# A change to a kernel

A Trainium2 kernel in Tile for eight cores. Each change is traced through the code before it is run; then its result is given, and at the end why.

## The inputs

From the reference program:

~~~python
D_MODEL = 1024
BATCH = 1
SEQ = 512
DEPTH = 2
DEC_BATCH = 1
DEC_SEQ = 1024
PAST_LEN = 128
HEAD_DIM = 64
A_HEADS = 8
A_KV_HEADS = 2
A_GROUP = A_HEADS // A_KV_HEADS
WINDOW = 128
BLOCK = 128
N_BUCKETS = 32
MAX_DIST = 128
B_HEADS = 4
B_NOPE = 64
B_ROPE = 32
B_V = 64
Q_RANK = 192
KV_RANK = 128
ROPE_THETA = 10000.0
Q_BLOCK = 128
C_HEADS = 4
GRID_W = 64
KH_MAX = 8
KW = 16
A_W = A_HEADS * HEAD_DIM
A_KV_W = A_KV_HEADS * HEAD_DIM
B_W = B_HEADS * B_V
C_W = C_HEADS * HEAD_DIM
MIX_W = A_W + B_W + C_W
IN_SIZES = (A_W, A_KV_W, A_KV_W, A_W,
            Q_RANK, KV_RANK, B_ROPE, B_W,
            C_W, C_W, C_W, C_W)
IN_W = sum(IN_SIZES)
DEEPNORM_ALPHA = (2 * DEPTH) ** 0.25
DEEPNORM_BETA = (8 * DEPTH) ** -0.25
LN_EPS = 1e-5
RMS_EPS = 1e-6
NEG = -1e30
kernel_name = 'hybrid_parallel_heads_encoder'
_drawn_inputs = setup_float32
def setup_float32(seed: int = 0) -> dict:
    key = jax.random.key(0)
    ks = jax.random.split(key, 20)
    f32 = jnp.float32
    nrm = lambda k, shape: jax.random.normal(k, shape, dtype=f32)
    col_scale = jnp.concatenate([
        jnp.full((n,), DEEPNORM_BETA if i in (2, 10) else 1.0, dtype=f32)
        for i, n in enumerate(IN_SIZES)])
    return {
        'x_prompt': nrm(ks[0], (BATCH, SEQ, D_MODEL)),
        'x_sample': nrm(ks[1], (DEC_BATCH, DEC_SEQ, D_MODEL)),
        'ln_in_g': 1.0 + 0.02 * nrm(ks[2], (D_MODEL,)),
        'ln_in_b': 0.02 * nrm(ks[3], (D_MODEL,)),
        't5_table': 0.1 * nrm(ks[4], (N_BUCKETS, A_HEADS)),
        'w_in': nrm(ks[5], (DEPTH, D_MODEL, IN_W)) * (D_MODEL ** -0.5) * col_scale,
        'w_uq': nrm(ks[6], (DEPTH, Q_RANK, B_HEADS * (B_NOPE + B_ROPE))) * (Q_RANK ** -0.5),
        'q_norm_g': 1.0 + 0.02 * nrm(ks[7], (DEPTH, Q_RANK)),
        'kv_norm_g': 1.0 + 0.02 * nrm(ks[8], (DEPTH, KV_RANK)),
        'w_uk': nrm(ks[9], (DEPTH, KV_RANK, B_HEADS * B_NOPE)) * (KV_RANK ** -0.5),
        'w_uv': nrm(ks[10], (DEPTH, KV_RANK, B_HEADS * B_V)) * (KV_RANK ** -0.5) * DEEPNORM_BETA,
        'sink': 0.5 * nrm(ks[11], (DEPTH, A_HEADS)),
        'rpb': 0.1 * nrm(ks[12], (DEPTH, C_HEADS, 2 * KH_MAX - 1, 2 * KW - 1)),
        'w_out': nrm(ks[13], (DEPTH, MIX_W, D_MODEL)) * (MIX_W ** -0.5) * DEEPNORM_BETA,
        'ln_g': 1.0 + 0.02 * nrm(ks[14], (DEPTH, D_MODEL)),
        'ln_b': 0.02 * nrm(ks[15], (DEPTH, D_MODEL)),
    }
def setup_float32(seed=0):
    import zlib
    import numpy as np
    out = dict(_drawn_inputs(seed))
    spreads = {}
    factors = {'ln_in_g': 2.79,
     'ln_in_b': 2.975,
     't5_table': 8.0,
     'w_uq': 7.892,
     'q_norm_g': 8.0,
     'kv_norm_g': 8.0,
     'w_uk': 8.0,
     'w_uv': 6.987,
     'sink': 64.0,
     'rpb': 8.0,
     'w_out': 3.045}
    for name, (base, spread) in spreads.items():
        noise = np.random.default_rng([zlib.crc32(name.encode()), seed]).standard_normal(out[name].shape)
        drawn = base * np.exp(spread * noise) if base else spread * noise
        out[name] = __import__('jax').numpy.asarray(drawn.astype(out[name].dtype))
    for name, factor in factors.items():
        out[name] = (out[name] * factor).astype(out[name].dtype)
    return out
def setup_inputs():
    return {k: jnp.asarray(v).astype(jnp.bfloat16) for k, v in setup_float32(0).items()}
~~~

## The kernel

This version passes the check below. Parts that the changes do not touch are left out, as marked.

~~~python
import math
import numpy as np
import concourse.bass as bass
from concourse import mybir
F32 = mybir.dt.float32
F16 = mybir.dt.float16
BF16 = mybir.dt.bfloat16
ALU = mybir.AluOpType
ACT = mybir.ActivationFunctionType
AX = mybir.AxisListType
NEG = -1e30
DEPTH = 2
ALPHA = (2 * DEPTH) ** 0.25
LN_EPS = 1e-5
RMS_EPS = 1e-6
SCALE_B = 96.0 ** -0.5
GROUPS = [list(range(8))]
# ... lines 18 to 27 left out
def _consts():
# ... lines 29 to 50 left out
    for i in range(8):
        st = 2 * min(max(i - 2, 0), 3)
# ... lines 53 to 61 left out
def kernel(tc, ins, outs):
# ... lines 63 to 72 left out
    pid = nc.partition_id()
# ... lines 74 to 78 left out
    V, S, P, T = nc.vector, nc.scalar, nc.gpsimd, nc.tensor
    I32 = mybir.dt.int32
    RB = "R p f -> S p R f"
# ... lines 82 to 90 left out
    ):
        def mm():
            return psM.tile([128, 512], F32, name="mm")
        def load(name, shape, dt, src, eng=nc.sync, pool=None, **kw):
            t = (pool or cp).tile(shape, dt, name=name, **kw)
            eng.dma_start(out=t[:], in_=src)
            return t
        xin = {}
        for n, m, _ in TOK:
            src = ins["x_sample" if n == "s" else "x_prompt"]
            xin[n] = load(f"xin_{n}", [m, 1024], BF16, src[0, :, :], pool=wp, tag={"s": "cvw", "p": "ckp"}[n])
        gb = wp.tile([54, 128], BF16, name="gb")
        V.memset(gb[:], 0.0)
        pack = load("pack", [128, 896], BF16, d_pack[:, :], nc.scalar)
        idbf, flipA, flipP, maskCp = pack[:, 0:128], pack[:, 128:256], pack[:, 256:384], pack[:, 384:896]
        for r0, ap, eng in (
            (0, ins["ln_in_g"][:].rearrange("(k p) -> k p", p=128), nc.scalar),
            (8, ins["ln_in_b"][:].rearrange("(k p) -> k p", p=128), nc.scalar),
            (16, ins["ln_g"][:, :].rearrange("l (k p) -> (l k) p", p=128), nc.gpsimd),
            (32, ins["ln_b"][:, :].rearrange("l (k p) -> (l k) p", p=128), nc.gpsimd),
            (48, ins["kv_norm_g"][:, :], nc.gpsimd),
            (50, ins["q_norm_g"][:, 0:128], nc.gpsimd),
        ):
            eng.dma_start(out=gb[r0:r0 + ap.shape[0], :], in_=ap)
        nc.gpsimd.dma_start(out=gb[52:54, 0:64], in_=ins["q_norm_g"][:, 128:192])
        chunks = {"kv": (512, 768), "ckv": (2144, 2656), "b": (1280, 1888), "q": (0, 512), "cq": (1888, 2144), "ag": (768, 1280), "cg": (2656, 2912)}
        def load_win(l, names, w):
            wsrc = ins["w_in"][l, :, :].rearrange("(k p) c -> p k c", p=128)
            for nme in names:
                a, b = chunks[nme]
                t = wpn.tile([128, 8, b - a], BF16, name=f"w_{nme}")
                nc.sync.dma_start(out=t[:], in_=wsrc[:, :, a:b])
                w[nme] = (t, a)
            return w
        def load_wout(l):
            r = []
            for j, nme in enumerate(("q", "ag")):
                t = wpn.tile([128, 8, 512], BF16, name=f"w_{nme}")
# ... lines 129 to 135 stand in the diff
        t5oh = load("t5oh", [33, 1024], BF16, d_t5oh[:, :], nc.gpsimd, wp, tag="Q1")
        rpn = wp.tile([24, 8, 64], BF16, name="rpn", tag="kw")
        V.memset(rpn[:], 0.0)
        nc.gpsimd.dma_start(out=rpn[4:19, :, 0:31], in_=ins["rpb"][:, :, :, :].rearrange("l h r c -> r (l h) c"))
# ... lines 140 to 150 stand in the diff
        id32 = cp.tile([128, 128], F32, name="id32")
        V.tensor_copy(id32[:], idbf)
        id16 = cp.tile([128, 128], F16, name="id16")
        V.tensor_copy(id16[:], idbf)
        wuqr, wukd = [], []
        def permute_w(l):
            wr = cp.tile([128, 2, 2, 4, 32], BF16, name=f"wuqr{l}")
            for k, kk in ((0, 128), (1, 64)):
                wv_ = wuqs[0:kk, k, l, :].rearrange("p (h d) -> p h d", h=4)
                P.tensor_copy(wr[0:kk, k, 0, :, :], wv_[:, :, 64:96])
                P.tensor_copy(wr[0:kk, k, 1, :, 0:16], wv_[:, :, 80:96])
                P.tensor_copy(wr[0:kk, k, 1, :, 16:32], wv_[:, :, 64:80])
            wuqr.append(wr)
            wd = cp.tile([128, 4, 2, 64], BF16, name=f"wukd{l}")
            for e in range(2):
                P.tensor_copy(wd[:, :, e, :], wks[:, l, :].rearrange("p (h d) -> p h d", h=4))
# ... lines 167 to 175 left out
        def rsqrt(r, v, iv, av):
            c = 0.703952253
            V.tensor_single_scalar(iv, v.bitcast(I32), 1, op=ALU.logical_shift_right)
            V.tensor_scalar(r.bitcast(I32), iv, -1.0, float(0x5F1FFFF9), op0=ALU.mult, op1=ALU.add)
            for a, b, m in ((-c, 2.38924456 * c, 1), (-0.5, 1.5, 1)):
                V.tensor_tensor(av, r, r, op=ALU.mult)
                V.scalar_tensor_tensor(av, av, a, v, op0=ALU.mult, op1=ALU.mult)
                V.scalar_tensor_tensor(r, av, b, r, op0=ALU.add, op1=ALU.mult)
        def spread(ps_ap, colS, colP, p0):
            T.transpose(ps_ap[:, 0:128], colS.to_broadcast([128, 128]), id32[:])
            T.transpose(ps_ap[:, 128:192], colP[p0:p0 + 64, :].to_broadcast([64, 128]), id32[p0:p0 + 64, p0:p0 + 64])
        def colzero(ps):
            T.matmul(ps[:, 0:4], id32[:], zero4[:], start=True, stop=False)
        def colsum(ps, c, src, k, one, stop=False):
            T.matmul(ps[:, c:c + 1], src[0:k, 0:128], one[0:k, :], start=False, stop=False)
            T.matmul(ps[:, c + 1:c + 2], src[0:k, 64:192], one[0:k, :], start=False, stop=stop)
        gbT = cp.tile([128, 54], F32, name="gbT")
        x = cp.tile([128, 8, 192], F32, name="x")
        gcol = {-1: (0, 8), 0: (16, 32), 1: (24, 40)}
        xt = {}
# ... lines 196 to 202 stand in the diff
                for o, m, a in src(j):
                    V.tensor_tensor(t[:, :, o:o + m], a, R[:, None, o:o + m].to_broadcast([128, 2, m]), op=ALU.mult)
# ... lines 205 to 219 stand in the diff
            T.transpose(pts[:, k * 128:(k + 1) * 128], xin["s"][:, k * 128:(k + 1) * 128], idbf)
        for k in range(8):
            T.transpose(ptp[:, k * 64:(k + 1) * 64], xin["p"][:, k * 128:(k + 1) * 128], idbf[0:64, 0:64])
        T.transpose(ptp[:, 512:528], gb[0:16, :], idbf[0:16, 0:16])
        mv = sp.tile([128, 2, 2], F32, name="ln_mv")
        V.memset(mv[:], 1.0)
        for z, (n, m, _) in enumerate(TOK):
            st = sp.tile([128, 2, 6], F32, name="ln_st")
            for i in range(2):
                V.bn_stats(out=st[0:m, i, :], in_=xin[n][:, i * 512:(i + 1) * 512])
            V.bn_aggr(out=mv[0:m, z, :], in_=st[0:m, :, :].rearrange("p a b -> p (a b)"))
        V.tensor_copy(gbT[:, 0:16], ptp[:, 512:528])
        r4 = sp.tile([128, 4], F32, name="ln_r4")
        rv = sp.tile([128, 2], F32, name="ln_v2")
        ri = sp.tile([128, 4], I32, name="rs_i")
        ra = sp.tile([128, 4], F32, name="rs_a")
        V.tensor_scalar_add(rv[:], mv[:, :, 1], LN_EPS)
        rsqrt(r4[:, 0:2], rv[:], ri[:, 0:2], ra[:, 0:2])
        V.scalar_tensor_tensor(r4[:, 2:4], mv[:, :, 0], -1.0, r4[:, 0:2], op0=ALU.mult, op1=ALU.mult)
# ... lines 239 to 245 stand in the diff
            (0, 128, pts[:, 2 * j * 128:(2 * j + 2) * 128].rearrange("p (k t) -> p k t", k=2)),
            (128, 64, ptp[:, 2 * j * 64:(2 * j + 2) * 64].rearrange("p (k t) -> p k t", k=2))), rn[:, 0, :], rn[:, 1, :])
        def late_consts():
            pt = psT.tile([128, 1024], BF16, name="tp")
            T.transpose(pt[:, 0:54], gb[:], idbf[0:54, 0:54])
            V.tensor_copy(gbT[:, 16:54], pt[:, 16:54])
            V.tensor_scalar_mul(gbT[:, 50:54], gbT[:, 50:54], SCALE_B)
# ... lines 253 to 256 left out
        def t5_vectors():
            v5 = wp.tile([8, 1024], BF16, name="v5", tag="Q2")
            for i in range(2):
                ps = mm()
                T.matmul(ps[0:8, :], t5[:], t5oh[:, i * 512:(i + 1) * 512], start=True, stop=True)
                V.tensor_copy(v5[:, i * 512:(i + 1) * 512], ps[0:8, :])
            d5 = dp.tile([8, 1024], BF16, name="d5")
            nc.sync.dma_start(out=d5[:, :], in_=v5[:])
            b5 = d5[:, :]
            nc.sync.dma_start(out=biasA[:, :, 0:384], in_=skew(b5, uA * 128 + (256 - 127), 128, 8, 1024, 384))
            for e in range(2):
                nc.sync.dma_start(out=biasAp[e * 64:(e + 1) * 64, :, 0:320], in_=skew(b5, uP * 64 + (256 - 63 + e * 1024), 64, 4, 2048, 320))
# ... lines 269 to 284 left out
        def flips_A():
            for h in range(8):
                flip(flipA, biasA[:, h, 0:384], 384)
            for h in range(4):
                flip(flipP, biasAp[:, h, 0:320], 320)
        def flips_C():
            for h in range(4):
                for c in range(2):
                    flip(flipA, biasC[:, h, c * 320:(c + 1) * 320], 320, maskC[:, c * 320:(c + 1) * 320])
            for b in range(2):
                flip(flipP, biasCp[:, b, :], 512, maskCp)
        cnt = [0]
        def evac(out, in_):
            cnt[0] += 1
            (S.copy if cnt[0] % 3 else V.tensor_copy)(out, in_)
        for l in range(DEPTH):
            WD = win0 if l == 0 else load_win(l, chunks, {})
            hp = l == 0
            xh, xl = xt["h"], xt["l"]
            def W(k, a, b):
                for t, c0 in WD.values():
                    if c0 <= a and b <= c0 + t.shape[2]:
                        return t[:, k, a - c0:b - c0]
                raise KeyError((a, b))
            if l == 0:
                load_win(0, ("ag", "cg"), win0)
            permute_w(l)
            wb = WD["b"][0]
            wmix = wp.tile([128, 8, 128], BF16, name="wmix", tag="ckw")
            P.tensor_copy(wmix[:, :, 0:64], wb[:, :, 128:192])
            P.tensor_copy(wmix[:, :, 64:96], wb[:, :, 320:352])
            P.tensor_copy(wmix[:, :, 96:112], wb[:, :, 336:352])
            P.tensor_copy(wmix[:, :, 112:128], wb[:, :, 320:336])
            def projT(ps_ap, lhs_of_k, hl=False):
                for k in range(8):
                    T.matmul(ps_ap, lhs_of_k(k), xh[:, k, :], start=k == 0, stop=k == 7 and not hl)
                    if hl:
                        T.matmul(ps_ap, lhs_of_k(k), xl[:, k, :], start=False, stop=k == 7)
            snd1 = wp.tile([128, 960], F16, name="snd1")
            nv = 512 if hp else 256
            g1 = wp.tile([128, 8, 960], F16, name="g1")
            sndp = wp.tile([64, 384 + nv], F16, name="sndp")
# ... lines 327 to 371 stand in the diff
            colsum(st, 0, sq[:, 1, :], 64, ocol[192])
            colsum(st, 2, sq[:, 2, :], 128, ocol[128], True)
            vv = sp.tile([128, 4], F32, name="rms_v")
            V.tensor_scalar_add(vv[:], st[:, 0:4], RMS_EPS)
            rr = sp.tile([128, 4], F32, name="rms_r")
# ... lines 377 to 400 stand in the diff
            V.tensor_tensor(krt[64:96, 0, :], pB[64:96, :], rope[64:96, 0, :], op=ALU.mult)
            V.tensor_tensor(krt[64:96, 1, :], pB[96:128, :], rope[96:128, 1, :], op=ALU.mult)
# ... lines 403 to 419 stand in the diff
                    for j, c in enumerate((ch, cl)):
                        T.matmul(ps[:, (h - h0) * 192:(h - h0 + 1) * 192], wukd[l][:, h, :, :], c[:, 2, :], start=j == 0, stop=j == 1)
                pv = ps[:, 0:384].rearrange("p (h t) -> p h t", h=2)
                S.copy(X1[:, h0:h0 + 2, :], pv)
                V.tensor_tensor(X2[0:64, h0:h0 + 2, :], pv[0:64], X1[0:64, h0:h0 + 2, :], op=ALU.subtract)
            for n, m, o in TOK:
                ps = mm()
                for j, c in enumerate((ch, cl)):
                    T.matmul(ps[0:m, 0:256], c[:, 2, o:o + m], wuvs[:, l, :], start=j == 0, stop=j == 1)
                dst = snd2[:, 1536:1536 + nv] if n == "s" else sndp[:, 384:384 + nv]
                S.copy(dst[:, 0:256], ps[0:m, 0:256])
                if hp:
                    V.tensor_tensor(dst[:, 256:512], ps[0:m, 0:256], dst[:, 0:256], op=ALU.subtract)
            with tc.collective(replica_groups=GROUPS, shared_outs=[g2[:], gp[0:64]], sems=2) as cc:
                inc2 = cc.remote_dma_broadcast_einops(gp[0:64], sndp[:], remote_sem=cc.sems[1], repeat=RB)
# ... lines 435 to 440 stand in the diff
            ps = mm()
            for j in range(2):
                for i, (k, kk, c) in enumerate(kcs):
                    for e in range(2):
                        h = 2 * j + e
                        T.matmul(ps[e * 64:(e + 1) * 64, j * 192:(j + 1) * 192], wuqs[0:kk, k, l, h * 96:h * 96 + 64], c[0:kk, k, :], start=i == 0, stop=i == 3)
            pv = ps[:, 0:384].rearrange("p (j t) -> p j t", j=2)
            qt = wp.tile([128, 2, 192], F16, name="qt")
            S.copy(qt[:], pv)
            V.tensor_tensor(Q1[64:128, 0::2, :], pv[0:64], qt[0:64], op=ALU.subtract)
            V.tensor_tensor(Q1[64:128, 1::2, :], pv[64:128], qt[64:128], op=ALU.subtract)
            for q_ in (Q1, Q2):
                for e in range(2):
                    P.tensor_copy(q_[0:64, e::2, :], qt[e * 64:(e + 1) * 64])
            ps = mm()
            for z in range(2):
                for i, (k, kk, c) in enumerate(kcs):
                    T.matmul(ps[:, z * 192:(z + 1) * 192], wuqr[l][0:kk, k, z, :, :], c[0:kk, k, :], start=i == 0, stop=i == 3)
            qrt = wp.tile([128, 2, 192], F32, name="qrt")
            V.tensor_tensor(qrt[:], ps[:, 0:384].rearrange("p (z t) -> p z t", z=2), rope[:], op=ALU.mult)
            for h in range(4):
# ... lines 462 to 485 stand in the diff
            vw = wp.tile([128, 3, 128], F16, name="vw")
            V.tensor_copy(vw[:], g1[:, bass.ds(sA, 3), 576:704])
            ckw = wp.tile([128, 2, 5, 128], F16, name="ckw")
            for b in range(2):
                V.tensor_copy(ckw[:, b, :, :], g1[:, bass.ds(sP, 5), 192 + b * 192:320 + b * 192])
            cvw = wp.tile([128, 5, 256], F16, name="cvw")
            P.tensor_copy(cvw[:], g1[:, bass.ds(sP, 5), 704:960])
            kwp = wp.tile([128, 321], F16, name="kwp")
            V.tensor_copy(kwp[:, 0:320].rearrange("p (s t) -> p s t", s=5), g1[:, bass.ds(sP, 5), 128:192])
            V.memset(kwp[:, 320:321], 0.0)
            ckp = wp.tile([128, 2, 8, 64], F16, name="ckp")
            for b in range(2):
                P.tensor_copy(ckp[:, b, :, :], g1[:, :, 192 + b * 192 + 128:192 + b * 192 + 192])
            vwp = wp.tile([128, 3, 128], F16, name="vwp")
            def move_p():
# ... lines 501 to 503 left out
            og = wp.tile([128, 10, 192], F16, name="og")
            def prob(w):
                return wp.tile([128, 1024], F16, name="pr", bufs=3)
            def smax(ps_ap, bias_ap, nm, den, pr_ap, w):
                if bias_ap is not None:
                    V.tensor_tensor_reduce(out=ps_ap, in0=ps_ap, in1=bias_ap, scale=1.0, scalar=-NEG, op0=ALU.add, op1=ALU.min, accum_out=nm)
                    S.activation(pr_ap, ps_ap, ACT.Exp, bias=nm, scale=-1.0, accum_out=den)
                else:
                    V.tensor_reduce(out=nm, in_=ps_ap, axis=AX.X, op=ALU.max, negate=True)
                    S.activation(pr_ap, ps_ap, ACT.Exp, bias=nm, scale=1.0, accum_out=den)
# ... lines 514 to 519 left out
            def cols():
                return [sp.tile([128, 2], F32, name=k, bufs=4) for k in ("nm", "den")]
            def transposes(u, chunks_):
                pt = psT.tile([128, 1024], F16, name="tp")
# ... lines 524 to 533 left out
            def done(po, c0, nb, sl):
                w = sl.stop - sl.start
                pv = po[:, 0:nb * w].rearrange("p (c t) -> p c t", c=nb)
                if c0 == 4:
                    t = wp.tile([128, 384], F32, name="tmp", bufs=3)
# ... lines 539 to 547 left out
            units = []
# ... lines 549 to 551 left out
                    u["ps"] = ps = psS.tile([128, 2, 512], F32, name="S")
# ... lines 553 to 581 left out
                    u["ps"] = ps = psS.tile([128, 1024], F32, name="S")
# ... lines 583 to 610 left out
                    u["ps"] = ps = psS.tile([128, 1024], F32, name="S")
# ... lines 612 to 635 left out
                    u["ps"] = ps = psS.tile([128, 1024], F32, name="S")
# ... lines 637 to 657 left out
            def b_unit(h):
                u = {}
                def s1():
                    u["ps"] = ps = psS.tile([128, 1024], F32, name="S")
                    for j, q_ in enumerate((Q1, Q2)):
                        for c in range(2):
                            T.matmul(ps[:, c * 512:(c + 1) * 512], q_[:, h, sS], g2[:, c * 4:c * 4 + 4, j * 768 + h * 192:j * 768 + h * 192 + 128], start=j == 0, stop=j == 1)
                def s2():
                    nm, den = cols()
                    u["pr"] = pr = prob(0)
                    smax(u["ps"][:], None, nm[:, 0:1], den[:, 0:1], pr[:], 1024)
                    scale_rows([pr[:]], den, 1)
                def s3():
                    transposes(u, [(i * 128, i * 128 + 128) for i in range(8)])
                def s4():
                    if h == 0:
                        acc["B"] = mm()
                    if h % 2 == 0:
                        acc["pT"] = u["pT"]
                        return
                    po = acc["B"]
                    for i in range(8):
                        for j in range(nhl):
                            for e, pT in enumerate((acc["pT"], u["pT"])):
                                hh = h - 1 + e
                                T.matmul(po[e * 64:(e + 1) * 64, (h // 2) * 128:(h // 2) * 128 + 128],
                                         g2[:, i, 1536 + j * 256 + hh * 64:1600 + j * 256 + hh * 64], pT[:, i, :],
                                         start=i == 0 and j == 0, stop=i == 7 and j == nhl - 1)
                    if h == 3:
                        done(po, 4, 2, sS)
                return s1, s2, s3, s4
            def bp_unit(t):
                u = {}
                def s1():
                    u["ps"] = ps = psS.tile([128, 1024], F32, name="S")
                    for j, q_ in enumerate((Q1, Q2)):
                        for e in range(2):
                            h = 2 * t + e
                            T.matmul(ps[e * 64:(e + 1) * 64, 0:512], q_[:, h, sQ], g2[:, :, j * 768 + h * 192 + 128:j * 768 + h * 192 + 192], start=j == 0, stop=j == 1)
                def s2():
                    nm, den = cols()
                    u["pr"] = pr = prob(0)
                    smax(u["ps"][:, 0:512], None, nm[:, 0:1], den[:, 0:1], pr[:, 0:512], 512)
                    scale_rows([pr[:, 0:512]], den, 1)
                def s3():
                    transposes(u, [(i * 128, i * 128 + 128) for i in range(4)])
                def s4():
                    if t == 0:
                        acc["Bp"] = mm()
                    po = acc["Bp"]
                    for i in range(4):
                        for j in range(nhl):
                            for e in range(2):
                                h = 2 * t + e
                                T.matmul(po[e * 64:(e + 1) * 64, t * 64:(t + 1) * 64], gp[:, 2 * i, 384 + j * 256 + h * 64:448 + j * 256 + h * 64],
                                         u["pT"][:, i, e * 64:(e + 1) * 64], start=i == 0 and j == 0, stop=i == 3 and j == nhl - 1)
# ... lines 714 to 737 stand in the diff
            seq = [(c, c) for c in range(8)] + ([(8, 4), (9, 5)] if hp else [])
            def stats(j, q):
                for i in range(2):
                    for z, a in ((0, x[:, 2 * j + i, :]), (1, q[:, i * 192:(i + 1) * 192])):
                        T.matmul(stt[:, z, 0:192], ones[:], a, start=j == 0 and i == 0, stop=j == 3 and i == 1)
            prev = None
            for j in range(4):
                ps = mm()
                for i in range(2):
                    d = 2 * j + i
                    for q, (a, c) in enumerate(seq):
                        T.matmul(ps[:, i * 192:(i + 1) * 192], WO[d // 4][:, c, (d % 4) * 128:(d % 4) * 128 + 128], og[:, a, :], start=q == 0, stop=q == len(seq) - 1)
                if prev is not None:
                    stats(*prev)
                yv = x[:, 2 * j:2 * j + 2, :].rearrange("p c t -> p (c t)")
                V.scalar_tensor_tensor(yv, yv, ALPHA, ps[:, 0:384], op0=ALU.mult, op1=ALU.add)
                t = wp.tile([128, 384], F32, name="tmp", bufs=3)
# ... lines 755 to 761 stand in the diff
            S.copy(mean[:], stt[:, 0, 0:192])
            S.activation(m2[:, 1, :], stt[:, 0, 0:192], ACT.Square)
            V.scalar_tensor_tensor(m2[:, 0, :], stt[:, 1, 0:192], LN_EPS, m2[:, 1, :], op0=ALU.add, op1=ALU.subtract)
# ... lines 765 to 791 stand in the diff
~~~

## The check

Each version is built for the chip and then run in the instruction-level simulator with its race detector on. The run must end, and the outputs must be finite and agree with the reference within bounds. A version can fail by a data race, a semaphore race, a deadlock, NaN or inf, wrong values, a read of memory that it has not written, or a refusal by the build. The simulator fills memory that was never written with NaN and refuses most reads of bytes that still belong to an earlier tile. Tile gives a tile its slot at its first write; tiles of one tag take their slots in the order in which the code first writes them, while other ready work may be reordered; a deadlock over slots is found when the kernel is built. The race detector takes semaphore waits and drains, with what follows from them, as order. Queue order serves between TensorE's matmuls and transposes, except in the row-tile case below; on another engine it does not order a compute instruction's write after an earlier compute instruction's read, whatever the distance. It also counts as data races, when nothing orders them, two engines on one PSUM bank and 32-partition quadrant, reads included; two matmuls from different row tiles of one tiling mode into one bank and quadrant; and two Pool instructions in which different Q7 cores both read or both write the same 16 partitions, the cores being counted from each operand's start partition. A wait on an engine's compute instruction covers its earlier compute instructions. Most reads of SBUF or PSUM bytes last written under another tensor's name are refused, padding included.

## Change 1, to the kernel above

~~~diff
--- before.py
+++ after.py
@@ -129,7 +129,7 @@
                 nc.sync.dma_start(out=t[:], in_=ins["w_out"][l, :, j * 512:(j + 1) * 512].rearrange("(k p) c -> p k c", p=128))
                 r.append(t)
             return r
-        win0 = load_win(0, ("kv", "ckv", "b"), {})
+        win0 = load_win(0, ("b", "kv", "ckv"), {})
         t5 = wp.tile([33, 8], BF16, name="t5")
         V.memset(t5[:], NEG)
         nc.gpsimd.dma_start(out=t5[0:32, :], in_=ins["t5_table"][:, :])
@@ -140,11 +140,11 @@
         dC = dp.tile([8, 24, 64], BF16, name="dC")
         rope = load("rope", [128, 2, 192], F32, d_rope[bass.ds(pid, 1), :, :].rearrange("o p (z c) -> (o p) z c", z=2))
         wuqs = cp.tile([128, 2, 2, 384], BF16, name="wuq")
-        nc.gpsimd.dma_start(out=wuqs[:, 0, :, :], in_=ins["w_uq"][:, 0:128, :].rearrange("l p c -> p l c"))
-        nc.gpsimd.dma_start(out=wuqs[0:64, 1, :, :], in_=ins["w_uq"][:, 128:192, :].rearrange("l p c -> p l c"))
-        wks = load("wuk", [128, 2, 256], BF16, ins["w_uk"][:, :, :].rearrange("l p c -> p l c"), nc.gpsimd, wp)
-        wuvs = load("wuv", [128, 2, 256], BF16, ins["w_uv"][:, :, :].rearrange("l p c -> p l c"), nc.gpsimd)
-        sk16 = load("sink", [128, 16], BF16, ins["sink"][:, :].rearrange("(o l) n -> o (l n)", o=1).to_broadcast([128, 16]), nc.gpsimd)
+        nc.sync.dma_start(out=wuqs[:, 0, :, :], in_=ins["w_uq"][:, 0:128, :].rearrange("l p c -> p l c"))
+        nc.sync.dma_start(out=wuqs[0:64, 1, :, :], in_=ins["w_uq"][:, 128:192, :].rearrange("l p c -> p l c"))
+        wks = load("wuk", [128, 2, 256], BF16, ins["w_uk"][:, :, :].rearrange("l p c -> p l c"), nc.sync, wp)
+        wuvs = load("wuv", [128, 2, 256], BF16, ins["w_uv"][:, :, :].rearrange("l p c -> p l c"), nc.sync)
+        sk16 = load("sink", [128, 16], BF16, ins["sink"][:, :].rearrange("(o l) n -> o (l n)", o=1).to_broadcast([128, 16]), nc.sync)
         nc.sync.dma_start(out=dC[:, :, :].rearrange("a r c -> r a c"), in_=rpn[:])
         load_win(0, ("q", "cq"), win0)
         maskC = load("maskC", [128, 640], BF16, d_maskC[bass.ds(pid, 1), :, :].rearrange("o p c -> (o p) c"), pool=wp)
@@ -196,7 +196,7 @@
         def new_x():
             xt["h"] = wp.tile([128, 8, 192], F16, name="xh")
             xt["l"] = wp.tile([128, 8, 192], F16, name="xl")
-        def normalize(l, src, R, NM, sink=None):
+        def normalize(l, src, R, NM):
             g0, b0 = gcol[l]
             for j in range(4):
                 t = wp.tile([128, 2, 192], F32, name="lnt", tag="tmp", bufs=3)
@@ -205,15 +205,11 @@
                 V.tensor_tensor(t[:], t[:], NM[:, None, :].to_broadcast([128, 2, 192]), op=ALU.add)
                 for k in (2 * j, 2 * j + 1):
                     g, b = gbT[:, g0 + k:g0 + k + 1], gbT[:, b0 + k:b0 + k + 1]
-                    if sink is not None:
-                        sink(k, t[:, k % 2, :], g, b)
-                        continue
                     S.activation(xt["h"][:, k, :], t[:, k % 2, :], ACT.Identity, scale=g, bias=b)
                     P.tensor_scalar(x[:, k, :], t[:, k % 2, :], g, b, op0=ALU.mult, op1=ALU.add)
-            if sink is None:
-                for j in range(4):
-                    sl = slice(2 * j, 2 * j + 2)
-                    V.tensor_tensor(xt["l"][:, sl, :], x[:, sl, :], xt["h"][:, sl, :], op=ALU.subtract)
+            for j in range(4):
+                sl = slice(2 * j, 2 * j + 2)
+                V.tensor_tensor(xt["l"][:, sl, :], x[:, sl, :], xt["h"][:, sl, :], op=ALU.subtract)
         pts = psT.tile([128, 1024], BF16, name="tp")
         ptp = psT.tile([128, 1024], BF16, name="tp")
         for k in range(8):
@@ -239,7 +235,7 @@
         bc = mm()
         spread(bc[:, 0:192], r4[:, 0:1], r4[:, 1:2], 0)
         spread(bc[:, 192:384], r4[:, 2:3], r4[:, 3:4], 0)
-        rn = wp.tile([128, 2, 192], F32, name="rn")
+        rn = wp.tile([128, 2, 192], F32, name="rn", tag="qrt")
         S.copy(rn[:], bc[:, 0:384].rearrange("p (z t) -> p z t", z=2))
         new_x()
         normalize(-1, lambda j: (
@@ -327,45 +323,39 @@
             gp = wp.tile([128, 8, 384 + nv], F16, name="gp")
             snd2 = wp.tile([128, 1536 + nv], F16, name="snd2")
             g2 = wp.tile([128, 8, 1536 + nv], F16, name="g2")
+            pl = psS.tile([128, 1024], F32, name="S")
+            pA, pB, pC = pl[:, 0:192], pl[:, 192:384], pl[:, 512:704]
+            for i, xx in enumerate((xh, xl)):
+                for k in range(8):
+                    f, e = i == 0 and k == 0, i == 1 and k == 7
+                    T.matmul(pC, W(k, 1472, 1600), xx[:, k, :], start=f, stop=e)
+                    T.matmul(pA, W(k, 1280, 1408), xx[:, k, :], start=f, stop=False)
+                    T.matmul(pB, wmix[:, k, :], xx[:, k, :], start=False, stop=e)
+            sq = wp.tile([128, 3, 192], F32, name="sq3")
+            S.activation(sq[:, 2, :], pC, ACT.Square)
+            S.activation(sq[:, 0, :], pA, ACT.Square)
+            S.activation(sq[0:64, 1, :], pB[0:64, :], ACT.Square)
             ta = psS.tile([128, 2, 512], F32, name="S")
-            tb = psS.tile([128, 2, 512], F32, name="S")
+            tb = [mm(), mm()]
             for k in range(8):
                 f, e = k == 0, k == 7
                 T.matmul(ta[:, 0, 0:192], W(k, 512, 640), xh[:, k, :], start=f, stop=False)
                 T.matmul(ta[:, 0, 192:384], W(k, 2144, 2272), xh[:, k, :], start=False, stop=e)
                 T.matmul(ta[:, 1, 0:192], W(k, 2272, 2400), xh[:, k, :], start=f, stop=e)
                 for z, (n, m, o) in enumerate(TOK):
-                    T.matmul(tb[0:m, z, 0:128], xh[:, k, o:o + m], W(k, 640, 768), start=f, stop=False)
-                    T.matmul(tb[0:m, z, 128:384], xh[:, k, o:o + m], W(k, 2400, 2656), start=False, stop=e)
+                    T.matmul(tb[z][0:m, 0:128], xh[:, k, o:o + m], W(k, 640, 768), start=f, stop=False)
+                    kv_last = T.matmul(tb[z][0:m, 128:384], xh[:, k, o:o + m], W(k, 2400, 2656), start=False, stop=e)
             S.copy(snd1[:, 0:384], ta[:, 0, 0:384])
             V.tensor_copy(snd1[:, 384:576], ta[:, 1, 0:192])
-            S.copy(snd1[:, 576:960], tb[:, 0, 0:384])
-            V.tensor_copy(sndp[:, 0:384], tb[0:64, 1, 0:384])
+            S.copy(snd1[:, 576:960], tb[0][:, 0:384])
+            V.tensor_copy(sndp[:, 0:384], tb[1][0:64, 0:384])
             with tc.collective(replica_groups=GROUPS, shared_outs=[g1[:]], sems=1) as cc:
                 inc = cc.remote_dma_broadcast_einops(g1[:], snd1[:], remote_sem=cc.sems[0], repeat=RB)
                 cc.wait_inc(cc.sems[0], inc, acquire=[g1[:]])
             if l == 0:
-                late_consts()
-                t5_vectors()
-            pl = psS.tile([128, 1024], F32, name="S")
-            pA, pB, pC = pl[:, 0:192], pl[:, 192:384], pl[:, 512:704]
-            projT(pC, lambda k: W(k, 1472, 1600), hl=True)
-            projT(pA, lambda k: W(k, 1280, 1408), hl=True)
-            projT(pB, lambda k: wmix[:, k, :], hl=True)
-            sq = wp.tile([128, 3, 192], F32, name="sq3")
-            S.activation(sq[:, 2, :], pC, ACT.Square)
-            S.activation(sq[:, 0, :], pA, ACT.Square)
-            S.activation(sq[0:64, 1, :], pB[0:64, :], ACT.Square)
-            aq = wp.tile([128, 4, 192], F16, name="aq")
-            def aq_pair(j):
-                ps = mm()
-                for i in range(2):
-                    for k in range(8):
-                        for g in range(2):
-                            h = 2 * j + i + 4 * g
-                            T.matmul(ps[g * 64:(g + 1) * 64, i * 192:(i + 1) * 192], W(k, h * 64, h * 64 + 64), xh[:, k, :], start=k == 0, stop=k == 7)
-                S.mul(aq[:, 2 * j:2 * j + 2, :].rearrange("p b t -> p (b t)"), ps[:, 0:384], -0.125)
-            aq_pair(0)
+                with tc.issue_after(kv_last.ins):
+                    late_consts()
+                    t5_vectors()
             st = mm()
             colzero(st)
             colsum(st, 0, sq[:, 0, :], 128, ocol[192])
@@ -377,24 +367,19 @@
             ri = sp.tile([128, 4], I32, name="rs_i")
             ra = sp.tile([128, 4], F32, name="rs_a")
             rsqrt(rr[:], vv[:], ri[:], ra[:])
-            aq_pair(1)
             bc = mm()
             spread(bc[:, 0:192], rr[:, 0:1], rr[:, 1:2], 64)
             spread(bc[:, 192:384], rr[:, 2:3], rr[:, 3:4], 64)
             bcs = wp.tile([128, 384], F32, name="bcs", tag="qrt")
             S.copy(bcs[:], bc[:, 0:384])
-            cn = wp.tile([128, 3, 192], F32, name="cn", tag="gtA")
+            cn = wp.tile([128, 3, 192], F32, name="cn", tag="og")
             P.memset(cn[64:128, 1, :], 0.0)
             lc = lambda c: gbT[:, c + l:c + l + 1]
-            V.scalar_tensor_tensor(cn[:, 2, :], pC, lc(48), bcs[:, 192:384], op0=ALU.mult, op1=ALU.mult)
-            V.scalar_tensor_tensor(cn[:, 0, :], pA, lc(50), bcs[:, 0:192], op0=ALU.mult, op1=ALU.mult)
-            V.scalar_tensor_tensor(cn[0:64, 1, :], pB[0:64, :], lc(52)[0:64, :], bcs[0:64, 0:192], op0=ALU.mult, op1=ALU.mult)
             ch = wp.tile([128, 3, 192], F16, name="ch")
             cl = wp.tile([128, 3, 192], F16, name="cl")
+            V.scalar_tensor_tensor(cn[:, 2, :], pC, lc(48), bcs[:, 192:384], op0=ALU.mult, op1=ALU.mult)
             S.copy(ch[:, 2, :], cn[:, 2, :])
             V.tensor_tensor(cl[:, 2, :], cn[:, 2, :], ch[:, 2, :], op=ALU.subtract)
-            S.copy(ch[:, 0:2, :], cn[:, 0:2, :])
-            V.tensor_tensor(cl[:, 0:2, :], cn[:, 0:2, :], ch[:, 0:2, :], op=ALU.subtract)
             X1 = snd2[:, 0:768].rearrange("p (h t) -> p h t", h=4)
             X2 = snd2[:, 768:1536].rearrange("p (h t) -> p h t", h=4)
             krt = wp.tile([128, 2, 192], F32, name="krt", tag="gtB")
@@ -403,17 +388,9 @@
             V.tensor_tensor(krt[64:96, 0, :], krt[64:96, 0, :], krt[64:96, 1, :], op=ALU.add)
             krb = krt[64:96, 0:1, :].to_broadcast([32, 4, 192])
             P.tensor_copy(X2[64:96, :, :], krb)
-            P.tensor_tensor(X2[96:128, :, :], krb, X2[64:96, :, :], op=ALU.subtract)
-            cq = wp.tile([128, 2, 128], F16, name="cq")
-            qbd = wp.tile([128, 2, 2, 64], F16, name="qbd")
-            P.memset(qbd[:], 0.0)
-            ps = mm()
-            for b in range(2):
-                projT(ps[:, b * 192:(b + 1) * 192], lambda k: W(k, 1888 + b * 128, 2016 + b * 128))
-            pv = ps[:, 0:384].rearrange("p (b t) -> p b t", b=2)
-            S.mul(cq[:], pv[:, :, 0:128], -0.125)
-            for e in range(2):
-                S.mul(qbd[e * 64:(e + 1) * 64, :, e, :], pv[e * 64:(e + 1) * 64, :, 128:192], -0.125)
+            kl1 = wp.tile([128, 192], F16, name="kl1", tag="qt")
+            V.tensor_tensor(kl1[96:128, :], krt[64:96, 0, :], X2[64:96, 0, :], op=ALU.subtract)
+            P.tensor_copy(X2[96:128, :, :], kl1[96:128, None, :].to_broadcast([32, 4, 192]))
             for h0 in (0, 2):
                 ps = mm()
                 for h in (h0, h0 + 1):
@@ -435,6 +412,40 @@
                 inc = cc.remote_dma_broadcast_einops(g2[:], snd2[:], remote_sem=cc.sems[0], repeat=RB)
                 cc.wait_inc(cc.sems[1], inc2, acquire=[gp[0:64]])
                 cc.wait_inc(cc.sems[0], inc, acquire=[g2[:]])
+            V.scalar_tensor_tensor(cn[:, 0, :], pA, lc(50), bcs[:, 0:192], op0=ALU.mult, op1=ALU.mult)
+            V.scalar_tensor_tensor(cn[0:64, 1, :], pB[0:64, :], lc(52)[0:64, :], bcs[0:64, 0:192], op0=ALU.mult, op1=ALU.mult)
+            S.copy(ch[:, 0:2, :], cn[:, 0:2, :])
+            V.tensor_tensor(cl[:, 0:2, :], cn[:, 0:2, :], ch[:, 0:2, :], op=ALU.subtract)
+            def four(blocks):
+                ps = psS.tile([128, 2, 512], F32, name="S")
+                for i, (a, hl) in enumerate(blocks):
+                    out = ps[:, i // 2, (i % 2) * 192:(i % 2) * 192 + 192]
+                    projT(out, lambda k: W(k, a, a + 128), hl=hl)
+                return ps[:, :, 0:384]
+            aq = wp.tile([128, 4, 192], F16, name="aq")
+            ps = psS.tile([128, 2, 512], F32, name="S")
+            for i in range(4):
+                for k in range(8):
+                    for g in range(2):
+                        h = i + 4 * g
+                        T.matmul(ps[g * 64:(g + 1) * 64, i // 2, (i % 2) * 192:(i % 2) * 192 + 192], W(k, h * 64, h * 64 + 64), xh[:, k, :], start=k == 0, stop=k == 7)
+            S.mul(aq[:].rearrange("p (z b) t -> p z (b t)", z=2), ps[:, :, 0:384], -0.125)
+            gtA = wp.tile([128, 6, 192], F16, name="gtA")
+            gtB = wp.tile([128, 2, 192], F32, name="gtB")
+            def silu2(dst, ps, nz):
+                th = wp.tile([128, 2, 384], F32, name="th", tag="sq3")
+                S.activation(th[:, 0:nz, :], ps, ACT.Tanh, scale=0.5)
+                V.scalar_tensor_tensor(dst, th[:, 0:nz, :], 1.0, ps, op0=ALU.add, op1=ALU.mult)
+            cq = wp.tile([128, 2, 128], F16, name="cq")
+            qbd = wp.tile([128, 2, 2, 64], F16, name="qbd")
+            P.memset(qbd[:], 0.0)
+            ps = four([(1888, False), (2016, False), (2656, False), (2784, False)])
+            pv = ps[:, 0, :].rearrange("p (b t) -> p b t", b=2)
+            S.mul(cq[:], pv[:, :, 0:128], -0.125)
+            for e in range(2):
+                S.mul(qbd[e * 64:(e + 1) * 64, :, e, :], pv[e * 64:(e + 1) * 64, :, 128:192], -0.125)
+            silu2(gtA[:, 4:6, :].rearrange("p b t -> p (b t)")[:, None, :], ps[:, 1:2, :], 1)
+            silu2(gtA[:, 0:4, :].rearrange("p (z b) t -> p z (b t)", z=2), four([(768 + 128 * i, False) for i in range(4)]), 2)
             Q1 = wp.tile([128, 4, 192], F16, name="Q1")
             Q2 = wp.tile([128, 4, 192], F16, name="Q2")
             kcs = [(0, 128, ch), (0, 128, cl), (1, 64, ch), (1, 64, cl)]
@@ -462,24 +473,15 @@
                 sl = slice(32 * h, 32 * h + 32)
                 V.tensor_tensor(Q2[64:96, h, :], qrt[sl, 0, :], qrt[sl, 1, :], op=ALU.add)
             P.tensor_copy(Q2[96:128, :, :], Q2[64:96, :, :])
+            silu2(gtB[:].rearrange("p b t -> p (b t)")[:, None, :], four([(1632, hp), (1760, hp)])[:, 0:1, :], 1)
             if l == 0:
-                flips_A()
-                flips_C()
+                with tc.issue_after(kv_last.ins):
+                    flips_A()
+                    flips_C()
             sk = sk16[:, l * 8:(l + 1) * 8]
             P.tensor_scalar_mul(biasA[:, :, 384], sk, -1.0)
             for e in range(2):
                 P.tensor_scalar_mul(biasAp[e * 64:(e + 1) * 64, :, 320], sk[e * 64:(e + 1) * 64, e::2], -1.0)
-            gtA = wp.tile([128, 6, 192], F16, name="gtA")
-            gtB = wp.tile([128, 2, 192], F32, name="gtB")
-            def gate(j):
-                a, dst, hl = (
-                    (768, gtA[:, 0:2], False), (1024, gtA[:, 2:4], False), (1632, gtB[:], hp), (2656, gtA[:, 4:6], False))[j]
-                ps = mm()
-                for i in range(2):
-                    projT(ps[:, i * 192:(i + 1) * 192], lambda k: W(k, a + i * 128, a + i * 128 + 128), hl=hl)
-                th = wp.tile([128, 384], F32, name="tmp", bufs=3)
-                S.activation(th[:], ps[:, 0:384], ACT.Tanh, scale=0.5)
-                V.scalar_tensor_tensor(dst.rearrange("p b t -> p (b t)"), th[:], 1.0, ps[:, 0:384], op0=ALU.add, op1=ALU.mult)
             kw = wp.tile([128, 385], F16, name="kw")
             V.tensor_copy(kw[:, 0:384].rearrange("p (s t) -> p s t", s=3), g1[:, bass.ds(sA, 3), 0:128])
             V.memset(kw[:, 384:385], 0.0)
@@ -714,24 +716,73 @@
                     if t == 1:
                         done(po, 4, 2, sQ)
                 return s1, s2, s3, s4
+            def run(units, fill={}):
+                nu = len(units)
+                for i in range(nu + 3):
+                    if i < nu:
+                        units[i][0]()
+                    if 0 <= i - 2 < nu:
+                        units[i - 2][2]()
+                    if i < nu:
+                        units[i][1]()
+                    for f in fill.get(i, []):
+                        f()
+                    if 0 <= i - 3 < nu:
+                        units[i - 3][3]()
             units = [a_unit(b) for b in range(4)] + [c_unit(h) for h in range(4)]
             units += [ap_unit(i) for i in range(4)] + [cp_unit(b) for b in range(2)]
-            units += [b_unit(h) for h in range(4)] + [bp_unit(t) for t in range(2)]
-            fill = {0: [lambda: gate(0)], 1: [lambda: gate(1)], 2: [lambda: gate(3)], 4: [lambda: gate(2)], 6: [move_p]}
-            WO = None
-            nu = len(units)
-            for i in range(nu + 3):
-                if i < nu:
-                    units[i][0]()
-                if 0 <= i - 2 < nu:
-                    units[i - 2][2]()
-                if i < nu:
-                    units[i][1]()
-                for f in fill.get(i, []):
-                    f()
-                if 0 <= i - 3 < nu:
-                    units[i - 3][3]()
             WO = load_wout(l)
+            if l == DEPTH - 1:
+                gl, bl = (load(nme, [128, 1024], BF16, ins[nme][l, :].rearrange("(o n) -> o n", o=1).to_broadcast([128, 1024]), pool=wpn, tag=tg)
+                          for nme, tg in (("ln_g", "w_cg"), ("ln_b", "w_cq")))
+                run(units + [bp_unit(t) for t in range(2)], {2: [move_p]})
+                def last(n, m, o):
+                    xt_ = wp.tile([m, 1024], F32, name="xtok", tag="snd2") if n == "s" else wpn.tile([m, 1024], F32, name="xtok", tag="w_kv")
+                    for j in range(2):
+                        ps = mm()
+                        for i in range(4):
+                            T.transpose(ps[0:m, i * 128:(i + 1) * 128], x[:, j * 4 + i, o:o + m], id32[:])
+                        S.mul(xt_[:, j * 512:(j + 1) * 512], ps[0:m, :], ALPHA)
+                    return xt_
+                def project(n, m, o, xt_):
+                    st = sp.tile([128, 2, 6], F32, name="ln_st")
+                    ps = psS.tile([128, 2, 512], F32, name="S")
+                    for j in range(2):
+                        for c in range(8):
+                            T.matmul(ps[0:m, j, :], og[:, c, o:o + m], WO[j][:, c, :], start=c == 0, stop=c == 7)
+                        xv = xt_[:, j * 512:(j + 1) * 512]
+                        V.tensor_tensor(xv, xv, ps[0:m, j, :], op=ALU.add)
+                        V.bn_stats(out=st[0:m, j, :], in_=xv)
+                    mv = sp.tile([128, 2], F32, name="ln_mv2")
+                    V.bn_aggr(out=mv[0:m, :], in_=st[0:m, :, :].rearrange("p a b -> p (a b)"))
+                    rr = sp.tile([128, 2], F32, name="ln_rr")
+                    rv = sp.tile([128, 1], F32, name="ln_rv")
+                    ri = sp.tile([128, 1], I32, name="ln_ri")
+                    ra = sp.tile([128, 1], F32, name="ln_ra")
+                    V.tensor_scalar_add(rv[0:m], mv[0:m, 1:2], LN_EPS)
+                    rsqrt(rr[0:m, 0:1], rv[0:m], ri[0:m], ra[0:m])
+                    V.scalar_tensor_tensor(rr[0:m, 1:2], mv[0:m, 0:1], -1.0, rr[0:m, 0:1], op0=ALU.mult, op1=ALU.mult)
+                    res = wp.tile([m, 1024], BF16, name="xo_" + n, tag={"s": "xh", "p": "xl"}[n])
+                    for j in range(4):
+                        sl = slice(j * 256, (j + 1) * 256)
+                        S.activation(xt_[:, sl], xt_[:, sl], ACT.Identity, scale=rr[0:m, 0:1], bias=rr[0:m, 1:2])
+                        eng = P if j == 3 else V
+                        eng.tensor_tensor(xt_[:, sl], xt_[:, sl], gl[0:m, sl], op=ALU.mult)
+                        eng.tensor_tensor(res[:, sl], xt_[:, sl], bl[0:m, sl], op=ALU.add)
+                    return res
+                def send(n, m, src, tag):
+                    every = wp.tile([m, 8, 1024], BF16, name=f"every_{n}", tag=tag)
+                    with tc.collective(replica_groups=GROUPS, shared_outs=[every[:]], sems=1) as cc:
+                        inc = cc.remote_dma_broadcast_einops(every[:], src[:], remote_sem=cc.sems[0], repeat=RB)
+                        cc.wait_inc(cc.sems[0], inc, acquire=[every[:]])
+                    nc.sync.dma_start(out=outs[1 if n == "s" else 0][0, :, :].rearrange("(r p) f -> p r f", p=m), in_=every[:], cond=pid == 0)
+                xp = project("p", 64, 128, last("p", 64, 128))
+                xs = last("s", 128, 0)
+                send("p", 64, xp, "g1")
+                run([b_unit(h) for h in range(4)])
+                send("s", 128, project("s", 128, 0, xs), "g2")
+                break
+            run(units + [b_unit(h) for h in range(4)] + [bp_unit(t) for t in range(2)], {2: [move_p]})
             if l == 0:
                 biasC, biasCp = load_biasC(1)
             stt = psS.tile([128, 2, 512], F32, name="S")
@@ -755,7 +806,7 @@
                 S.activation(t[:], yv, ACT.Square)
                 prev = (j, t)
             stats(*prev)
-            rn = wp.tile([128, 2, 192], F32, name="rn")
+            rn = wp.tile([128, 2, 192], F32, name="rn", tag="qrt")
             m2 = wp.tile([128, 2, 192], F32, name="ln_m2", tag="sq3")
             ri = wp.tile([128, 192], I32, name="ln_ri", tag="gtB")
             mean = wp.tile([128, 192], F32, name="ln_mu", tag="gtA")
@@ -765,27 +816,6 @@
             rsqrt(rn[:, 0, :], m2[:, 0, :], ri[:], m2[:, 1, :])
             V.scalar_tensor_tensor(rn[:, 1, :], mean[:], -1.0, rn[:, 0, :], op0=ALU.mult, op1=ALU.mult)
             xv = lambda j: ((0, 192, x[:, 2 * j:2 * j + 2, :]),)
-            if l < DEPTH - 1:
-                flips_C()
-                new_x()
-                normalize(l, xv, rn[:, 0, :], rn[:, 1, :])
-            else:
-                xo = wp.tile([128, 8, 192], BF16, name="xo", tag="xh")
-                xs = wp.tile([128, 1024], BF16, name="xs", tag="snd1")
-                xp = wp.tile([64, 1024], BF16, name="xp", tag="sndp")
-                pts = psT.tile([128, 1024], BF16, name="tp")
-                ptp = psT.tile([128, 1024], BF16, name="tp")
-                def out_block(k, t, g, b):
-                    S.activation(xo[:, k, :], t, ACT.Identity, scale=g, bias=b)
-                    T.transpose(pts[:, k * 128:(k + 1) * 128], xo[:, k, 0:128], idbf)
-                    T.transpose(ptp[0:64, k * 128:(k + 1) * 128], xo[:, k, 128:192], idbf)
-                normalize(l, xv, rn[:, 0, :], rn[:, 1, :], out_block)
-        V.tensor_copy(xs[:], pts[:])
-        S.copy(xp[:], ptp[0:64, :])
-        for n, m, t, tag in (("p", 64, xp, "res_p"), ("s", 128, xs, "g2")):
-            res = wp.tile([m, 8, 1024], BF16, name=f"res_{n}", tag="g2")
-            with tc.collective(replica_groups=GROUPS, shared_outs=[res[:]], sems=1) as cc:
-                inc = cc.remote_dma_broadcast_einops(res[:], t[:], remote_sem=cc.sems[0], repeat=RB)
-                cc.wait_inc(cc.sems[0], inc, acquire=[res[:]])
-            with tc.If(pid == 0):
-                nc.sync.dma_start(out=outs[1 if n == "s" else 0][0, :, :].rearrange("(r p) f -> p r f", p=m), in_=res[:])
+            flips_C()
+            new_x()
+            normalize(l, xv, rn[:, 0, :], rn[:, 1, :])
~~~

### Trace

1. The diff, in order.
 - `win0` loads `b`, `kv`, `ckv` in a new order.
 - Five weight loads move from `nc.gpsimd` to `nc.sync`.
 - `normalize` loses `sink`, and `rn` takes tag `qrt`.
 - pA/pB/pC are computed first, interleaved over k in `pl`; `tb` becomes two `mm()` tiles.
 - `late_consts`, `t5_vectors` and the flips go under `issue_after`.
 - `cn` takes tag `og`; `kl1` is new, in tag `qt`.
 - The pA/pB half of `cn` moves behind the second collective.
 - `four` and `silu2` replace the gates; `th` takes tag `sq3`.
 - `run` is factored out.
 - The last layer is rewritten token-major: `last`, `project`, `send`, with tags snd2, w_kv, xh, xl, g1, g2, w_cg, w_cq and a DMA with `cond=`.

2. Loads. The moved sources and targets are all BF16, so nothing casts. The Trainium skill (DMA) ties only casts and accumulates to the Pool queue, and plain copies may leave SP. The `sink` load repeats a source, which that page permits. This closes.

3. Does interleaving in `pl` lose partial sums? pA is columns 0:192 and pB 192:384 of bank 0; pC is bank 1. At i=0, k=0, `T.matmul(pA, ..., start=f, stop=False)` has 128 output partitions and clears all four quadrants' bits. pB then comes with `start=False`, finds clear bits and overwrites. At i=0, k=1 both add. At i=1, k=0, `f` is false, so nothing clears, and pB ends at i=1, k=7. Every trip writes pA before pB. The PSUM page of the Trainium skill states this idiom for disjoint columns. pC has its own bank and start.

4. `tb`: each z has its own bank. Columns 0:128 start at k=0, and 128:384 follow with `start=False` and 128 or 64 partitions, the same quadrants as the starter. Reads take 0:384 of `tb[0]` and partitions 0:64 of `tb[1]`, all written. Two `mm` tiles are live together, as the old code's units' accumulators beside the gates' `ps` also relied on; both go free at the four copies, before the `ps` of `t5_vectors`.

5. Can slots cycle? `pl` holds one S slot and `ta` another. `ta` goes free after its two copies. The next S tile is aq's `ps`, and by then pB (krt), pA and pB (cn) have all been read in printed order. The `cn` reads depend on `bcs`, `st` and `gbT`, which use mm and psT tiles first written earlier. `issue_after` edges point back to `kv_last`, which itself depends only on weights, `xh` and the freed slots. No backward edge appears.

6. Tag reuse. `cn` (3*192*4 = 2304 B) in og (3840 B): its last readers are the ch/cl lines, before `og` is first written in the units; in layer 1 the earlier og readers are layer 0's projection. The qrt chain is rn, bcs, qrt, rn, each dead before the next: bcs is last read by the moved `cn` lines, which precede `qrt`. krt in gtB ends with `kl1` and the copies to X2; gtB is first written by the last `silu2`. sq in sq3 ends with the colsums; `th` is 2*384*4 = 3072 B, so that slot grows by 768 B.

7. `kl1`: only 96:128 is written, and only 96:128 is read. Both inputs of the V instruction start at partition 64. The Pool copy reads and writes from partition 96, a single set of cores. X2[64:96] is a Pool write read by V, a dependency Tile tracks. The values equal the old subtraction, since all four heads share krt.

8. `four`: within a bank, block 0 completes all its k before block 1 starts, and the second start clears bits but not data. Columns: 1888..2144 lies in `cq`, 2656..2912 in `cg`, 768..1280 in `ag`, 1632..1888 in `b`; W raises no error. For cq, bank 0 gives cq/qbd and bank 1 the gtA[4:6] gate. With two blocks only bank 0 is written and `[:, 0:1, :]` is read. Shapes are [128,1,384] or [128,2,384] throughout. For aq, g=0 and g=1 land on partitions 0:64 and 64:128, separate quadrants, with i run in sequence. h = i + 4g matches the former 2j+i+4g.

9. `WO` is now loaded before the units. It replaces w_q and w_ag, whose readers (aq and the ag gate) are now printed earlier. `gl`/`bl` (2048 B) replace w_cg and w_cq (4096 B) after `four` read them. `xtok` for p is 4096 B in w_kv (8*256*2 = 4096 B); for s, 4096 B in snd2 (2048*2 = 4096 B at hp). They fit exactly.

10. Last layer, p first. `run(units + [bp...])` completes every s4 by i = nu+2, so og columns 128:192 of blocks 0..7 should be written by ap, cp and bp; the a/c writers' lines are left out, but their names and printed order are unchanged. `project` uses c = 0..7, equal to `seq` when hp is false. `og[:, c, o:o+m]` as stationary and `WO[j][:, c, :]` as moving give [m,512], one bank. The F16/BF16 mix existed with the roles swapped. `last` transposes x blocks j*4+i into columns i*128, scaled by ALPHA; x holds layer 0's normalised output. `xv` takes one PSUM input. bn_stats sees two halves of 512, as in the input norm. gl/bl follow feature order along the free axis. `rsqrt` gets [m,1] operands of equal start.

11. Can b units break p's work? They write og's sample columns while project p reads the others; the b accumulator holds one mm bank and no other mm tile is requested until it ends. `b_unit` h=0..3 stays in order, so the `acc["pT"]` pairing holds.

12. `send`: every_p is 8*1024*2 = 16384 B in g1 (was 15360 B); every_s fits g2's 32768 B. g1's readers are the window copies, g2's are the b/bp units, all printed before. Peers' readiness rests on `tc.collective`, as for the old `res` in g2. The p and s buffers no longer share a slot, and each has its own collective. `cond=pid == 0` replaces `tc.If`; the printed lines do not show its handling, and the wait before it is unconditional on every core.

13. Space: sq3 +768, g1 +1024, rn −1536, sndp −256 (1792 against 2048), snd1 −128, and a few 32 B statistics tiles. Growth is near zero.

14. No fault was followed to a failure. The riskiest new access is pB's `start=False` accumulation beside pA, closed by pA's 128-partition `start=f` just before it. Next is the reuse of g1 and g2 by remote broadcasts, closed by the printed order of their readers and the collective. What remains is the builder's treatment of `cond=` and `issue_after`. The forecast is a pass.

Verdict before the run: it passes the check (chance of passing: 77 in 100).

### Result

The version passed the check.

## Why change 1 passed

A near version deadlocked:

~~~text
concourse.bass_interp.DeadlockException: Deadlock detected!
Tile qbd_1990 (needed by I-1991, InstMemset from kernel.py::440) is waiting for a slot of tag 'qbd' (without tag= or offset=, a tile's tag is its name) of pool 'work' (bufs=1); all of that tag's slots are held by qbd_579.
Tile Q1_656 (needed by I-679, InstTensorCopy from kernel.py::464) is waiting for a slot of tag 'Q1' (without tag= or offset=, a tile's tag is its name) of pool 'work' (bufs=1); all of that tag's slots are held by t5oh_148.
[cut]
~~~

From that version to this one:

~~~diff
--- before.py
+++ after.py
@@ -356,4 +356,5 @@
                 with tc.issue_after(kv_last.ins):
                     late_consts()
+                    t5_vectors()
             st = mm()
             colzero(st)
@@ -476,5 +477,4 @@
             if l == 0:
                 with tc.issue_after(kv_last.ins):
-                    t5_vectors()
                     flips_A()
                     flips_C()
~~~

The easiest place to break was slot order, not arithmetic. `t5oh` is loaded under `tag="Q1"` and `v5` is written under `tag="Q2"`, so both must be finished before `Q1` and `Q2` are first written. The passing version keeps `t5_vectors()` right after `late_consts()`, ahead of `Q1 = wp.tile(...)`. Its matmuls read `t5oh` and its DMA reads `v5` before either slot is needed again.

The near version called `t5_vectors()` after the Q1/Q2 writes. The message then reads "Q1_656 ... held by t5oh_148": the first write of `Q1` waits for a slot whose last readers stand behind it.

A likely return path is that the `ps` tiles of `t5_vectors` come after the `ps` feeding Q1 and Q2 in their tag's order; the buffer count is not printed. `v5` would also queue behind `Q2`, which the b units hold until late. The `qbd_1990` line, a second-layer tile held by `qbd_579`, is likely a consequence.

That tiles of one tag are first written in code order is Tile's rule, as the check states it. In the passing version `issue_after(kv_last.ins)` points back to an earlier matmul that needs no slot which the wrapped helpers free, so it adds no cycle.

On a chip. No chip run of this version is shown, and a pass in the simulator leaves that open.

The trace in hindsight. The forecast was right, but no step looked at the risk the near version shows. Step 5 asked whether slots cycle and followed the S slots, the mm and psT tiles their readers need, and the `issue_after` edges, but not the tags Q1 and Q2. Step 6 listed tag reuse without `t5oh` in Q1 or `v5` in Q2.

Step 4 is loose in "both go free at the four copies": only two of the four copies read `tb`, those into `snd1[:, 576:960]` and `sndp[:, 0:384]`; the other two read `ta`.

Step 12 is loose in "the wait before it is unconditional on every core": `cc.wait_inc` here only declares the coming count and holds no engine; among what waits for the count is a core's later access to `every`, here the output DMA.

The result settles the doubts in steps 12 and 14 about `cond=pid == 0` and `issue_after` for the build and simulator. Step 10 rested on left-out writers of `og`.

To carry over. When a helper that reads a tile borrowing another tile's tag is moved or wrapped, check that its last read still stands before the tag's next owner is first written in the code.
